# A change to a kernel

A Trainium2 kernel in Tile. Each change is traced through the code before it is run; then its result is given, and at the end why.

## The inputs

From the reference program:

~~~python
D_MODEL = 1024
BATCH = 1
SEQ = 2048
DEPTH = 1
CHUNK = 64
N_META = 16
D_MIX = D_MODEL
HEAD_DIM = 64
LRU_WIDTH = D_MIX // 4
LRU_HEADS = LRU_WIDTH // HEAD_DIM
CONV_A = 4
LRU_C = 8.0
FOX_WIDTH = D_MIX // 2
FOX_HEADS = FOX_WIDTH // HEAD_DIM
Q_BLOCK = 128
RWKV_WIDTH = D_MIX - LRU_WIDTH - FOX_WIDTH
RWKV_HEADS = RWKV_WIDTH // HEAD_DIM
W_RANK = 64
A_RANK = 64
G_RANK = 128
V_RANK = 32
GN_EPS = 64e-5
A_COLS = 2 * LRU_WIDTH
B_COLS = 3 * FOX_WIDTH + FOX_HEADS
C_COLS = 3 * RWKV_WIDTH + W_RANK + A_RANK + G_RANK
D_IN = A_COLS + B_COLS + C_COLS
C_SPLITS = (RWKV_WIDTH, 2 * RWKV_WIDTH, 3 * RWKV_WIDTH, 3 * RWKV_WIDTH + W_RANK, 3 * RWKV_WIDTH + W_RANK + A_RANK)
D_FF = 2816
CONV_F = 3
EPS = 1e-6
kernel_name = "hybrid_lru_fox_rwkv7_stream_block"
~~~

## The kernel

This version passes the check below. Parts that the changes do not touch are left out, as marked.

~~~python
from contextlib import ExitStack, nullcontext
import concourse.bass as bass
import concourse.tile as tile
from concourse import mybir
from concourse.masks import make_identity
from concourse._compat import with_exitstack
F32 = mybir.dt.float32
F32R = mybir.dt.float32r
BF16 = mybir.dt.bfloat16
I32 = mybir.dt.int32
AF = mybir.ActivationFunctionType
ALU = mybir.AluOpType
AX = mybir.AxisListType
PSUM = bass.MemoryType.PSUM
DRAM = bass.MemoryType.DRAM
P = 128
D = 1024
KD = D // P
META = 16
# ... lines 20 to 23 left out
A_ROWS = 512
C_ROWS = 1024
FF = 2816
NFF = FF // P
class Core:
    def __init__(self, tc, ctx):
# ... lines 30 to 34 left out
        self.const = ctx.enter_context(tc.tile_pool(name="const", bufs=1))
# ... lines 36 to 39 left out
    def n(self, s):
        self.uid += 1
        return f"{s}_{self.uid}"
# ... lines 43 to 54 left out
def rsqrt(nc, y, x, t):
    stt = nc.vector.scalar_tensor_tensor
    nc.vector.tensor_scalar(y.bitcast(I32), x.bitcast(I32), -0.5, RSQRT_SEED, op0=ALU.mult, op1=ALU.add)
    for _ in range(3):
        stt(t, y, -0.5, y, op0=ALU.mult, op1=ALU.mult)
        nc.vector.tensor_tensor(t, t, x, op=ALU.mult)
        stt(y, t, 1.5, y, op0=ALU.add, op1=ALU.mult)
def rstd_from(nc, v, ss, width):
    stt = nc.vector.scalar_tensor_tensor
# ... lines 64 to 67 left out
    for _ in range(3):
        stt(t, y, hx, y, op0=ALU.mult, op1=ALU.mult)
        stt(y, t, 1.5, y, op0=ALU.add, op1=ALU.mult)
# ... lines 71 to 75 left out
    nc.scalar.activation(y, sums[0], AF.Sqrt, scale=1.0 / width, bias=ms)
    nc.vector.reciprocal(y, y)
    return y
def rstd_of(core, v, src, width, junk):
    ss = v[:, 4:5]
    if core.root:
        half = width // 2
        sums = ss, v[:, 5:6]
        for i, acc in enumerate(sums):
            cs = slice(half * i, half * i + half)
            core.nc.scalar.activation(junk[:, cs], src[:, cs], AF.Square, accum_out=acc)
        return rstd_root(core, v, sums, width)
    core.nc.scalar.activation(junk, src, AF.Square, accum_out=ss)
# ... lines 89 to 93 left out
    junk = pools["st"].tile([P, D], BF16, tag="sth", name=core.n("xj"))
# ... lines 95 to 101 left out
        ps = psum.tile([P, 4, P], F32, tag="mm", name=core.n("pst"))
# ... lines 103 to 107 left out
        for hi, lo, c, r0, n in pieces:
# ... lines 109 to 116 left out
def load_parts(core, raws, src, hi, lo):
    pool, tag, bufs = raws
    raw = pool.tile(list(hi.shape), F32, tag=tag, name=core.n("raw"), bufs=bufs)
# ... lines 120 to 122 left out
def mm3(nc, out, ah, al, bh, bl, first, last, more=False):
# ... lines 124 to 129 left out
def w_in_norm(core, pools, psum, x, meta, gain, scr, part, kept=False):
    tiles = [(0, META)] + [(META + P * i, P) for i in range(SEQ // P)]
    tiles = tiles[W_IN_TILES[part] : W_IN_TILES[part + 1]]
    t0 = tiles[0][0]
    n = sum(r for _, r in tiles)
    hi, lo = (
        pools["xn"].tile([P, KD, n], F32R, tag=f"x{s}{part % 2}", name=core.n("x" + s)) for s in "hl"
# ... lines 137 to 140 left out
    if part < 2:
        for i, t in enumerate((hi, lo)):
            flat = t[:].rearrange("p k t -> p (k t)").bitcast(F32)
            place = scr["xs"][part, i, :, : KD * n]
            core.nc.sync.dma_start(*((flat, place) if kept else (place, flat)))
    at = W_IN_SPLIT.get(part, len(tiles))
    blocks = []
    for tl in (tiles[:at], tiles[at:]):
        if tl:
            a, m = tl[0][0], sum(r for _, r in tl)
            cs = slice(a - t0, a - t0 + m)
# ... lines 152 to 156 left out
def w_in_step(core, pools, psum, weights, block, kind, c0, scr):
    nc = core.nc
    wh, wl = weights
    st = pools["st"]
    t0, n, tl, hi, lo = block
    ps = psum.tile([P, 512], F32, tag="mm", name=core.n("psp"))
    for k in range(KD):
        mm3(nc, ps[:, :n], wh[:, k], wl[:, k], hi[:, k], lo[:, k], k == 0, k == KD - 1)
    if kind in ("q", "k"):
        sc = 0.125 if kind == "q" else 1.0
        r0 = c0 - (512 if kind == "q" else 1024)
        oh = st.tile([P, 512], F32R, tag="sth", name=core.n("sth"))
        ol = st.tile([P, 512], F32R, tag="sth", name=core.n("stl"))
        nc.scalar.activation(oh[:, :n], ps[:, :n], AF.Copy, scale=sc)
        nc.vector.scalar_tensor_tensor(ol[:, :n], ps[:, :n], sc, oh[:, :n], op0=ALU.mult, op1=ALU.subtract)
        nc.sync.dma_start(scr[kind + "h"][r0 : r0 + P, t0 : t0 + n], oh[:, :n].bitcast(F32))
        nc.sync.dma_start(scr[kind + "l"][r0 : r0 + P, t0 : t0 + n], ol[:, :n].bitcast(F32))
        return
    o = st.tile([P, 512], F32, tag="sth", name=core.n("stp"))
    core.evac(o[:, :n], ps[:, :n])
    if kind != "v":
        r0 = c0 if kind == "a" else c0 - 2056 + A_ROWS
        nc.sync.dma_start(scr["p"][r0 : r0 + P, PAD + t0 : PAD + t0 + n], o[:, :n])
        return
    def turn():
        r0 = c0 - 1536
        pt = psum.tile([P, 4, P], F32, tag="mm", name=core.n("psv"))
        for i, (s, rows) in enumerate(tl):
            nc.tensor.transpose(pt[:rows, i], o[:, s - t0 : s - t0 + rows], core.ident[:])
        ot = st.tile([P, 4, P], F32, tag="sth", name=core.n("stv"))
        i0 = 0
        if tl[0][1] < P:
            s, rows = tl[0]
            core.evac(ot[:rows, 0], pt[:rows, 0])
            nc.sync.dma_start(scr["v"][s : s + rows, r0 : r0 + P], ot[:rows, 0])
            i0 = 1
        m = len(tl)
        core.evac(ot[:, i0:m], pt[:, i0:m])
        s = tl[i0][0]
        nc.sync.dma_start(
            scr["v"][s : s + P * (m - i0), r0 : r0 + P].rearrange("(j p) c -> p j c", p=P), ot[:, i0:m]
        )
    return turn
# ... lines 200 to 211 stand in the diff
            nc.tensor.matmul(ps[:, :n], w[:, k], hi[:, k], start=k == 0, stop=False)
            nc.tensor.matmul(ps[:, :n], w[:, k], lo[:, k], start=False, stop=k == KD - 1)
        a = pools["st"].tile([8, 512], F32, tag="sth", name=core.n("fa"))
        nc.scalar.activation(a[:, :n], ps[32:40, :n], AF.Copy)
        o = pools["st"].tile([8, 512], F32, tag="sth", name=core.n("fo"))
        nc.vector.tensor_tensor(o[:, :n], ps[0:8, :n], a[:, :n], op=ALU.add)
        nc.sync.dma_start(scr["f"][:, t0 : t0 + n], o[:, :n])
# ... lines 219 to 221 left out
class WIn:
    def __init__(self, core, pools, psum, w_in, scr):
        self.core, self.pools, self.psum, self.w_in, self.scr = core, pools, psum, w_in, scr
        self.waiting = None
    def units(self, blocks, columns):
        for kind, c0 in columns:
            w = w_in_weights(self.core, self.pools, self.w_in, c0)
            for block in blocks:
                after = w_in_step(self.core, self.pools, self.psum, w, block, kind, c0, self.scr)
                self.end()
                self.waiting = after
# ... lines 233 to 237 left out
def scratch(tc, ctx, core):
    dr = ctx.enter_context(tc.tile_pool(name="scr", bufs=1, space=DRAM))
    scr = {
# ... lines 241 to 251 left out
        "xs": dr.tile([2, 2, P, KD * (512 + META)], F32, name="scr_xs"),
        "us": dr.tile([NFF, P, 4 * 512], F32, name="scr_us"),
        "ds": dr.tile([DOWN_PAIRS, P, 4 * 512], F32, name="scr_ds"),
    }
    for s in ("qh", "ql", "kh", "kl"):
        scr[s] = dr.tile([512, T], F32, name="scr_" + s)
    return scr
NH = 8
NKT = 17
# ... lines 261 to 275 stand in the diff
    nc.vector.memset(core.ccol[:], 0.0)
# ... lines 277 to 288 stand in the diff
    if t0 == 0:
        core.fb = core.const.tile([NH, 1], F32, name="fb")
        nc.sync.dma_start(core.fb[:], f_bias.rearrange("(h o) -> h o", o=1))
    def new(s, dt=F32):
        return pools["st"].tile([NH, 512], dt, tag="sth", name=core.n("g" + s))[:, :n]
    x = new("k")
    nc.sync.dma_start(x, scr["f"][:, t0 : t0 + n])
    a = new("r")
    nc.scalar.activation(a, x, AF.Abs, bias=core.fb[:])
    nc.scalar.activation(a, a, AF.Exp, scale=-1.0)
    nc.scalar.activation(a, a, AF.Ln, bias=1.0)
    nc.vector.tensor_scalar(x, x, core.fb[:], 0.0, op0=ALU.add, op1=ALU.min)
    nc.vector.tensor_tensor(x, x, a, op=ALU.subtract)
    o = META if t0 else 0
    call = pools["nt"].tile([NH, D], F32, tag="nt_x", name=core.n("gc"))[:, : o + n]
# ... lines 304 to 306 left out
    nc.vector.tensor_tensor_scan(
        c, core.ones_8[:].to_broadcast([NH, n]), x, core.ctail[:, META - 1 :], op0=ALU.mult, op1=ALU.add
# ... lines 309 to 311 left out
    nc.scalar.activation(ch, c, AF.Copy, scale=-1.0)
    nc.vector.scalar_tensor_tensor(cl, c, -1.0, ch, op0=ALU.mult, op1=ALU.subtract)
    nc.sync.dma_start(scr["ch"][:, t0 : t0 + n], ch.bitcast(F32))
    nc.sync.dma_start(scr["cl"][:, t0 : t0 + n], cl.bitcast(F32))
    j0, full = (t0 - o) // P, (o + n) // P
    ps = R.pe()
    for i in range(full):
        nc.tensor.transpose(ps[:, NH * i : NH * i + NH], call[:, P * i : P * i + P], core.ident[:NH, :NH])
    js = slice(j0, j0 + full)
    nc.vector.tensor_copy(core.ccol[:, js].rearrange("p j h -> p (j h)"), ps[:, : NH * full])
    if t0 + n == T:
        ps = R.pe()
        nc.tensor.transpose(ps[:META, :NH], call[:, P * full :], core.ident[:NH, :NH])
        nc.vector.tensor_copy(core.ccol[:META, NKT - 1], ps[:META, :NH])
        js = slice(j0, j0 + full + 1)
    ps = R.pe()
    w = (js.stop - js.start) * NH
    nc.tensor.matmul(
        ps[:, :w], core.ones_row[:], core.ccol[0:1, js].rearrange("p j h -> p (j h)"), start=True, stop=True
    )
    nc.vector.tensor_copy(core.cref[:, js].rearrange("p j h -> p (j h)"), ps[:, :w])
class Attn:
    ONES = 4
    def __init__(self, core, pool, psum, more, second, scr):
        self.core, self.pool, self.psum, self.more, self.second, self.scr = core, pool, psum, more, second, scr
        self.wide, self.bank, self.place = False, 0, 0
# ... lines 338 to 343 stand in the diff
            q3 = pool.tile([P, 512], F32R, tag=f"q3_{i}", name=core.n("q3"), bufs=1)
            self.fixed(q3, None, self.ONES)
            self.ring["q3"].append(q3)
            q2 = pool.tile([P, 512], F32R, tag=f"q2_{i}", name=core.n("q2"), bufs=1)
            nc.vector.memset(q2[64:128].bitcast(F32), 0.0)
            self.ring["q2"].append(q2)
# ... lines 350 to 364 left out
    def next(self, s):
        self.turn[s] = (self.turn[s] + 1) % len(self.ring[s])
        return self.ring[s][self.turn[s]]
    def t(self, shape, tag, dt=F32, bufs=2):
        return self.pool.tile(shape, dt, tag=tag, name=self.core.n(tag), bufs=bufs)
    def ps(self, tag, bufs):
        return self.psum.tile([P, 512], F32, tag=tag, name=self.core.n(tag), bufs=bufs)
    def mx(self):
        self.bank = (self.bank + 1) % (3 if self.wide else 2)
# ... lines 374 to 379 left out
        nc, scr = self.nc, self.scr
# ... lines 381 to 402 left out
    def maxima(self, h, b, keys):
        nc, core, scr = self.nc, self.core, self.scr
        k1, k2, v1 = keys
        r = slice(64 * h, 64 * h + 64)
        t0, n, ref = META + 512 * b, 512, 4 * b
# ... lines 408 to 442 left out
        ps = self.mx()
        nc.tensor.transpose(ps[:nq, :rows], sh[:rows, :nq], core.ident[:rows, :rows])
        self.shift(q2.rearrange("p (i q) -> p i q", q=P), ps[:nq, :rows])
        bias = self.t([P, NKT], "bias", bufs=self.AHEAD + 1)
# ... lines 447 to 456 left out
    def meta(self):
        nc, core, scr = self.nc, self.core, self.scr
        tt = nc.vector.tensor_tensor
# ... lines 460 to 465 left out
        for t, r0, src in ((k2, 0, "kh"), (q3, 0, "qh"), (k1, 0, "kh"), (k1, 64, "kl"), (q1, 0, "qh"), (q1, 64, "qh"), (q2, 0, "ql")):
# ... lines 467 to 472 left out
        ps = eight(self.mx(), META)
# ... lines 474 to 482 left out
        ref, col = core.cref[:META, 0], core.ccol[:META, 0]
        nc.vector.scalar_tensor_tensor(sh[:, 0], sh[:, 0], -1.0, ref, op0=ALU.mult, op1=ALU.subtract)
        tt(sh[:, 1], ref, col, op=ALU.subtract)
        ps = self.mx()
        nc.tensor.transpose(ps[:NH, :META], sh[:, 0], core.ident[:META, :META])
        self.shift(q2, ps[:NH, :META])
        ps = eight(self.mx(), META)
# ... lines 490 to 497 left out
        po, den = eight(self.mx(), 64), eight(self.mx(), 64)
# ... lines 499 to 512 left out
    def weights(self, h, b, keys, queries, fill):
        nc, core, scr = self.nc, self.core, self.scr
        k1, k2, v1 = keys
        q1, q2, bias = queries
        t0, n = META + 512 * b, 512
# ... lines 518 to 523 left out
        sums, done = {}, 0
        def group_scores(group):
            nonlocal done
            out = []
            for jj in range(0, len(group), 2):
# ... lines 529 to 532 left out
                for j, rows, c0, mw, mo in group[jj : jj + 2]:
# ... lines 534 to 541 left out
                    if mw:
                        last = nc.gpsimd.affine_select(
                            out=p[:rows, :mw], in_=p[:rows, :mw], compare_op=ALU.is_ge, fill=0.0, base=mo,
                            pattern=[[1, mw]], channel_multiplier=-1,
# ... lines 546 to 550 left out
                sums["po"] = self.psum.tile([P, 512], F32, tag="pv", name=core.n("po"), bufs=1)
# ... lines 552 to 580 left out
        def ending(po, acc):
# ... lines 582 to 607 left out
            def scale():
# ... lines 609 to 633 left out
    AHEAD = 2
    def run(self):
        ready = []
        for half, bs in enumerate(((0, 1), (2, 3))):
            if half:
                self.meta()
            for h in range(NH):
                self.wide = (half, h) >= WIDE
                keys = self.keys(h, 4 * bs[-1] + 5)
                for b in bs:
                    gen, total, out = self.maxima(h, b, keys), self.pieces(b), []
                    def fill(share, gen=gen, total=total, out=out):
# ... lines 646 to 654 left out
        for _, _, f in self.later:
            f()
def columns(core, pool, psum, vecs, name, out=None):
# ... lines 658 to 661 left out
    at = 0
    rows = pool.tile([P, 512], F32, tag="sth", name=core.n("rows"))[:, :P]
# ... lines 664 to 679 left out
                rows = pool.tile([P, 512], F32, tag="sth", name=core.n("rows"))[:, :P]
# ... lines 681 to 684 left out
CH = 64
GN_EPS = 64e-5
C0R = A_ROWS
def rwkv_consts(core, pool, psum, w):
    nc = core.nc
    c = core.const
    col = columns(
# ... lines 692 to 705 left out
    up = c.tile([P, 256], F32, name="wa_up")
    nc.sync.dma_start(up[0:64, :], w["w_up"])
    nc.sync.dma_start(up[64:128, :], w["a_up"])
    gup = c.tile([P, 256], F32, name="g_up")
# ... lines 710 to 719 left out
    ps = psum.tile([P, 512], F32, tag="ae", bufs=AE, name=core.n("psspr"))
# ... lines 721 to 752 left out
    k["st"] = c.tile([P, 2, 64], F32, name="rstate")
# ... lines 754 to 756 left out
class Rwkv:
# ... lines 758 to 762 left out
        self.core, self.pool, self.dpool, self.psum, self.epsum = core, pool, dpool, psum, epsum
        self.scr, self.k = scr, k
        self.nc = core.nc
    def t(self, shape, tag, dt=F32, bufs=1):
        return self.pool.tile(shape, dt, tag="rw_" + tag, name=self.core.n("rw" + tag), bufs=bufs)
    def ps(self):
        return self.psum.tile([P, 512], F32, tag="at", name=self.core.n("rps"), bufs=2)
    def po(self):
        return self.epsum.tile([P, 512], F32, tag="ou", name=self.core.n("ops"), bufs=1)
    def pe(self):
        return self.epsum.tile([P, 512], F32, tag="ae", name=self.core.n("eps"), bufs=AE)
    def raw(self, row, c0, c1):
        raw = self.t([P, 2, 260], "raw", bufs=2)[:, :, : c1 - c0]
        self.nc.sync.dma_start(raw, self.scr["p"][row : row + 2 * P, c0:c1].rearrange("(p r) t -> r p t", p=2))
        return raw
    def mixed(self, row, col, c0, n, outs):
        nc, k = self.nc, self.k
        raw = self.raw(C0R + row, c0 - 1, c0 + n)
        v = lambda t: t.rearrange("p (c t) -> p c t", t=CH)
        for p, out in enumerate(outs):
            cc = slice(col + p, col + p + 1)
            nc.scalar.activation(out, v(raw[:, p, 1:]), AF.Copy, scale=k["omu"][:, cc])
            nc.vector.scalar_tensor_tensor(out, v(raw[:, p, :n]), k["mu"][:, cc], out, op0=ALU.mult, op1=ALU.add)
    def block(self, b):
        nch = 4 if b < 8 else 1
        n = CH * nch
        m2 = 2 * nch
        c0 = PAD + self.start(b)
        nc, k = self.nc, self.k
        tt = nc.vector.tensor_tensor
        stt = nc.vector.scalar_tensor_tensor
# ... lines 794 to 819 stand in the diff
            nc.scalar.activation(half(sq, p), half(kt, p), AF.Square, scale=pcol("k_k", p))
        ps = self.pe()
        for p in range(2):
            nc.tensor.matmul(ps[:4, :n], k["gat"][:, p], flat(half(sq, p)), start=p == 0, stop=p == 1)
        bk = self.t([P, m2, 2, CH], "bk")
        ks2, kinv, ktmp = bk[:4, :nch, 0], bk[:4, :nch, 1], bk[:4, nch:, 0]
        nc.vector.tensor_scalar(
            ks2, ps[:4, :n].rearrange("p (c t) -> p c t", t=CH), 1e-24, None, op0=ALU.max
# ... lines 828 to 830 left out
        nc.vector.tensor_tensor_scan(
            flat(cs), k["rst"][:, : 2 * n], flat(sig), 0.0, op0=ALU.mult, op1=ALU.add
        )
        tt(sig, cs, sig, op=ALU.subtract)
        e2, e3 = sig, cs
        nc.scalar.activation(e1, cs, AF.Exp, scale=-KAPPA)
        nc.scalar.activation(e2, sig, AF.Exp, scale=-KAPPA)
        nc.scalar.activation(e3, cs, AF.Exp, scale=KAPPA)
        kp = sq
        for p in range(2):
            nc.scalar.activation(half(kp, p), half(av, p), AF.Identity, scale=pcol("k_a_h", p), bias=pcol("oka", p))
        tt(kp[:], kt[:], kp[:], op=ALU.mult)
        for p in range(2):
            ps = self.pe()
            nc.tensor.matmul(ps[:, :n], k["spr"][:, p], kinv, start=True, stop=True)
            stt(flat(half(kt, p)), flat(half(kt, p)), pcol("k_k", p), ps[:, :n], op0=ALU.mult, op1=ALU.mult)
        kk = kt[:]
        stt(av, av, 1.0, kk, op0=ALU.add, op1=ALU.mult)
        r = self.t([P, m2, CH], "r")
        self.mixed(0, 0, c0, n, [half(r, 0), half(r, 1)])
        rav = self.t([P, m2, 3, CH], "rav", bufs=2)
        self.mixed(512, 4, c0, n, [half(rav, p)[:, :, 2] for p in range(2)])
        tt(rav[:, :, 0], r[:], e1, op=ALU.mult)
        tt(rav[:, :, 1], kk, e2, op=ALU.mult)
        stt(bk[:, :, 0], av, -0.5, e3, op0=ALU.mult, op1=ALU.mult)
# ... lines 856 to 862 stand in the diff
            nc.tensor.matmul(ps[:, :n], k["bones"][:], flat(half(kp, p)), start=True, stop=True)
            tt(half(bon, p), ps[:, :n].rearrange("p (c t) -> p c t", t=CH), half(rav, p)[:, :, 2], op=ALU.mult)
        yield
        yield from self.chunks(b, nch, sg, rav, bk, wc, bon)
    def chunks(self, b, nch, sg, rav, bk, wc, bon):
        nc, k, core = self.nc, self.k, self.core
        tt = nc.vector.tensor_tensor
        m2 = 2 * nch
        ni = 2 * m2
        sc = self.t([P, ni, 192], "sc", bufs=2)
        w3 = self.t([P, ni, P], "w3", bufs=2)
        mask = k["mask"][:].rearrange("p (o t) -> p o t", o=1)
        for c0 in range(0, m2, 4):
            m = min(4, m2 - c0)
            pss = [self.pe().rearrange("p (i t) -> p i t", t=P) for _ in range(2)]
            for i in range(m):
                for h, ps in enumerate(pss):
                    hs = slice(64 * h, 64 * h + 64)
                    nc.tensor.matmul(
                        ps[:, i], bk[hs, c0 + i].rearrange("p a t -> p (a t)"),
                        rav[hs, c0 + i, 0:2].rearrange("p a t -> p (a t)"), start=True, stop=True,
                    )
            for h, ps in enumerate(pss):
                tt(
                    sc[:, 2 * c0 + h : 2 * (c0 + m) : 2, 64:192], ps[:, :m], mask.to_broadcast([P, m, P]),
# ... lines 888 to 929 left out
        xu = self.t([P, 4, ni, 32], "xu")
# ... lines 931 to 996 left out
        gt, rp = self.t([P, m2, CH], "gt"), rav[:, :, 0]
# ... lines 998 to 1001 left out
        for c in range(0, m2, 4):
            m = min(4, m2 - c)
# ... lines 1004 to 1009 left out
            tt(rp[:, c : c + m], ps[:, :m, 64:128], rav[:, c : c + m, 0], op=ALU.add)
        st = self.t([P, nch + 1, 2, 64], "st")
        nc.vector.tensor_copy(st[:, 0], k["st"][:])
        gain = self.po().rearrange("p (c a t) -> p c a t", a=2, t=64)
        for c in range(nch):
            for h in range(2):
                for p in range(2):
                    j = 2 * (p * nch + c) + h
                    nc.tensor.matmul(
                        gain[64 * h : 64 * h + 64, c, p], sc[:, j, 0:64], w3[:, j, 0:64],
                        start=c == 0 and p == 0, stop=False, skip_group_check=True,
                    )
        for c in range(nch):
            for h in range(2):
                hs = slice(64 * h, 64 * h + 64)
                for p in range(2):
                    nc.tensor.matmul(
                        gain[hs, c, p], gt[hs, p * nch + c], st[hs, c, p], start=False, stop=True,
                        skip_group_check=True,
                    )
            nc.vector.tensor_copy(st[:, c + 1], gain[:, c])
        nc.vector.tensor_copy(k["st"][:], st[:, nch])
# ... lines 1032 to 1046 stand in the diff
            for kind in range(2):
                for p in range(2):
                    for c in range(nch):
                        q, u = divmod(c, 2)
                        pc = p * nch + c
                        j = 2 * pc + h
                        dst = ps[64 * u : 64 * u + 64, q, p]
                        if kind == 0:
                            nc.tensor.matmul(
                                dst, rp[hs, pc], st[hs, c, p], start=p == 0 and q == 0, stop=False,
                                skip_group_check=True,
                            )
                        else:
# ... lines 1060 to 1095 stand in the diff
        )
        yield
def lru_consts(core, pool, psum, w):
    nc = core.nc
    c = core.const
    col = columns(
        core, pool, psum,
# ... lines 1103 to 1105 left out
    k = {"conv_w": col[:, 0:8], "conv_b": col[:, 8:10], "ga_b": col[:, 10:12], "gx_b": col[:, 12:14]}
    lam = col[:, 14:16]
    for g in ("ga_w", "gx_w"):
        t = c.tile([P, 2, P], F32, name="lru_" + g)
        nc.vector.memset(t[:], 0.0)
        for h in range(4):
            hs = slice(64 * (h % 2), 64 * (h % 2) + 64)
            nc.sync.dma_start(t[hs, h // 2, hs], w[g][h])
        k[g] = t
    v = pool.tile([P, 512], F32, tag="sth", name="lruv")[:, :12].rearrange("p (a b) -> p a b", b=2)
    e, s, s2, acc, t, pos = (v[:, i] for i in range(6))
    nc.scalar.activation(e, lam, AF.Abs)
    nc.scalar.activation(e, e, AF.Exp, scale=-1.0)
# ... lines 1119 to 1137 left out
def lru_block(core, R, scr, k, b):
    nc = core.nc
    t0 = max(0, Rwkv.start(b))
    n = min(T, Rwkv.start(b + 1)) - t0
    c0 = PAD + t0
    tt = nc.vector.tensor_tensor
    stt = nc.vector.scalar_tensor_tensor
    for p in range(2):
        pc = slice(p, p + 1)
        u, r, g, al = (R.t([P, 256], "l" + s)[:, :n] for s in "urga")
        def load(row, c0, c1):
            raw = R.t([P, 260], "lraw")[:, : c1 - c0]
# ... lines 1150 to 1153 left out
        raw = load(0, c0 - 3, c0 + n)
# ... lines 1155 to 1160 left out
        ps = R.pe()
# ... lines 1162 to 1166 left out
        nc.scalar.activation(r, r, AF.Tanh, scale=0.5)
        nc.scalar.activation(al, al, AF.Exp)
        stt(r, r, 1.0, al, op0=ALU.add, op1=ALU.mult)
        stt(g, g, 1.0, u, op0=ALU.add, op1=ALU.mult)
        yield
        nc.scalar.activation(al, r, AF.Exp, scale=k["rate"][:, 0, pc])
        nc.scalar.activation(r, r, AF.Tanh, scale=k["rate"][:, 1, pc])
        tt(u, al, al, op=ALU.mult)
        stt(r, u, 1.0, r, op0=ALU.add, op1=ALU.mult)
        nc.vector.tensor_scalar(r, r, 1e-34, None, op0=ALU.max)
        nc.scalar.activation(r, r, AF.Sqrt)
        stt(g, g, 0.5, r, op0=ALU.mult, op1=ALU.mult)
# ... lines 1179 to 1183 left out
        tt(y, y, ya, op=ALU.mult)
        nc.scalar.activation(y, y, AF.Tanh, scale=0.7978845608028654)
        stt(y, y, 1.0, ya, op0=ALU.add, op1=ALU.mult)
        stt(u, u, 0.5, y, op0=ALU.mult, op1=ALU.mult)
        nc.sync.dma_start(scr["mix"][P * p : P * p + P, t0 : t0 + n], u)
        yield
class Banks:
    def __init__(self, core, pools):
        self.core, self.pools, self.wide, self.turn = core, pools, False, -1
    def next(self):
        if not self.wide:
            pool, tag, n = self.pools[-2]
        else:
            self.turn += 1
            ring = [p for p in self.pools for _ in range(p[2])]
            pool, tag, n = ring[self.turn % len(ring)]
        return pool.tile([P, 512], F32, tag=tag, name=self.core.n("pswo"), bufs=n)
# ... lines 1201 to 1207 left out
def w_out_tile(core, pool, psum, scr, w, x, meta, gain, s, rows, v):
    nc = core.nc
    wh, wl = w
    mh = pool.tile([P, KD, P], F32R, tag="mh", name=core.n("mh"))
    ml = pool.tile([P, KD, P], F32R, tag="ml", name=core.n("ml"))
    mixed = scr["mix"][:, s : s + rows].rearrange("(k p) t -> p k t", p=P)
# ... lines 1214 to 1217 left out
    for c in range(2):
        ps = psum.next()
        cs = slice(512 * c, 512 * c + 512)
# ... lines 1221 to 1227 left out
def add_normed(core, pool, halves, rows, gain, x, junk):
# ... lines 1229 to 1233 left out
    if core.root:
        r1 = rstd_root(core, v[:rows], (s0, s1), D)
    else:
        nc.vector.tensor_tensor(s0, s0, s1, op=ALU.add)
        r1 = rstd_from(nc, v[:rows], s0, D)
    for c in range(2):
        cs = slice(512 * c, 512 * c + 512)
# ... lines 1241 to 1243 left out
HALO = 2
FFN_TILES = [(0, HALO)] + [(HALO + P * i, P) for i in range(SEQ // P)]
FBLK = 342
FN = FBLK + HALO
# ... lines 1248 to 1254 left out
def ffn_norm(core, pool, psum, scr, s, rows, rs, gain, quarters, sup):
    nc = core.nc
    xt = pool.tile([P, D], F32, tag="nt_x", name=core.n("xt"))
    t0 = s + META - HALO
    nc.sync.dma_start(xt[:rows], scr["h"][t0 : t0 + rows, :])
    nc.vector.scalar_tensor_tensor(xt[:rows], xt[:rows], rs[:rows], gain[:rows], op0=ALU.mult, op1=ALU.mult)
    for half in range(2):
        ps = psum.tile([P, 4, P], F32, tag="mm", name=core.n("pst"))
# ... lines 1263 to 1265 left out
        for i, blk in enumerate("ab"):
            b0 = FBLK * (2 * sup + i)
# ... lines 1268 to 1271 left out
def ffn_quarters(core, pool, sup):
    t = pool.tile([P, len(QUARTERS), HK, FN], F32, tag="q", name=core.n("q"))
    q = {s: t[:, i] for i, s in enumerate(QUARTERS)}
    used = SEQ + HALO - FBLK * (2 * sup + 1)
# ... lines 1276 to 1279 left out
def ffn_sums(core, q, after=nullcontext):
    q["t3"] = q["b0"]
    for k in range(HK):
        for o, x, y in (("t1", "b0", "a0"), ("t2", "b1", "t1"), ("t3", "b1", "b0"), ("t4", "a1", "t2")):
            with after():
                core.nc.gpsimd.tensor_tensor(q[o][:, k], q[x][:, k], q[y][:, k], op=ALU.subtract)
            yield
def split(core, hi, lo, src, eng=None):
    core.nc.scalar.activation(hi, src, AF.Copy)
    (eng or core.nc.vector).tensor_tensor(lo, src, hi, op=ALU.subtract)
def ffn_operand(core, pools, q, i):
    core.slot = (getattr(core, "slot", -1) + 1) % len(pools)
    t = pools[core.slot].tile([P, 2, HK, FN], F32R, tag="xo", name=core.n("xo"))
# ... lines 1293 to 1299 stand in the diff
        for c in (0, 256):
            t = pool.tile([P, 4, 256], F32, tag="us", name=core.n("ds"), bufs=1)
            for i in range(2):
                nc.sync.dma_start(
                    t[:, 2 * i : 2 * i + 2],
# ... lines 1305 to 1314 stand in the diff
          "s3": ("g0", "v0", ALU.subtract)}
class UpWeights:
    def __init__(self, core, raws, ring, w_up, scr, j, sup):
        self.core, self.raws, self.ring, self.w_up, self.scr, self.j = core, raws, ring, w_up, scr, j
        self.own = sup == 0
        self.raw = {s: self.load(s) for s in ("g0", "v0", "v1", "g1")} if self.own else {}
    def new(self):
        return self.raws.tile([P, HK, P], F32, tag="uq", name=self.core.n("uq"))
    def load(self, s):
        raw, j = self.new(), self.j
        if s in SUMS:
            src = self.kept(s)
        else:
            r0, c0 = 512 * int(s[1]), FF * (s[0] == "v") + P * j
            src = self.w_up[r0 : r0 + 512, c0 : c0 + P].rearrange("(k p) c -> p k c", p=P)
        self.core.nc.sync.dma_start(raw[:], src)
        return raw
    def kept(self, s):
        a = 512 * SUMS.index(s)
        return self.scr["us"][self.j, :, a : a + 512].rearrange("p (k c) -> p k c", c=P)
    def operand(self, i):
        core, s = self.core, OPERANDS[i][0]
        if not self.own:
            raw = self.load(s)
        elif s in SUMS:
            x, y, op = SUM_OF[s]
            raw = self.raw[s] = self.raw["v0"] if s == "s3" else self.new()
            core.nc.gpsimd.tensor_tensor(raw[:], self.raw[x][:], self.raw[y][:], op=op)
            core.nc.sync.dma_start(self.kept(s), raw[:])
        else:
            raw = self.raw[s]
# ... lines 1346 to 1353 left out
DOWN_FROM = 14
DOWN_RAWS = 8
UWA, UWB, XO, UY, RAWS = 4, 6, 8, 6, 10
def ffn_up(core, raws, ring, pool, banks, w_up, cw, scr, between, tokens):
    nc = core.nc
    tt, stt = nc.vector.tensor_tensor, nc.vector.scalar_tensor_tensor
# ... lines 1360 to 1374 left out
        core.pooled = nc.gpsimd.tensor_tensor(v[:, :n], g[:, :n], v[:, :n], op=ALU.mult)
        nc.sync.dma_start(scr["ff"][P * j : P * j + P, b0 : b0 + n], v[:, :n])
    for at, (sup, j) in enumerate(units):
# ... lines 1378 to 1381 left out
        more = at + 1 < len(units)
        if more:
            ahead = UpWeights(core, raws, ring, w_up, scr, *units[at + 1][::-1])
        ws_next, bank = [], {}
        turn ^= 1
        for i, (name, (_, _, at_)) in enumerate(PRODUCTS.items()):
            w, x = ws[i], xs[i]
            first = at_ not in bank
            if first:
                bank[at_] = banks[turn].tile([P, 512], F32, tag="up", name=core.n("psu"))[:, :FN]
# ... lines 1392 to 1430 left out
def down_operands(core, raw, slot, w_down, scr, k):
    out = []
    for i, (_, s) in enumerate(DOWN_PRODUCTS.values()):
# ... lines 1434 to 1437 left out
        else:
            r0, c0 = P * (2 * k + int(s[1])), 512 * (s[0] == "r")
# ... lines 1440 to 1445 left out
class Down:
    def __init__(self, core, spool, fpool, epool, psum, scr, gain, out):
        self.core, self.spool, self.fpool, self.epool, self.psum = core, spool, fpool, epool, psum
        self.scr, self.gain, self.out = scr, gain, out
    def side(self, k, pair):
        core, nc = self.core, self.core.nc
# ... lines 1452 to 1454 left out
        if k == DOWN_PAIRS:
            fo = self.fpool.tile([P, 2, 4, P], F32R, tag="fo", name=core.n("fo"))
            split(core, fo[:, 0], fo[:, 1], u[:, 0:4])
            return {s: (fo[:, 0, i], fo[:, 1, i]) for i, s in enumerate(("b0", "a0", "b1", "a1"))}
        tt = nc.gpsimd.tensor_tensor
        b0, a0, b1, a1, s1, s2, s3, s4 = (u[:, i] for i in range(8))
        tt(s1, b0, b1, op=ALU.add)
        tt(s2, s1, a0, op=ALU.subtract)
        tt(s3, a0, b0, op=ALU.subtract)
        tt(s4, a1, s2, op=ALU.subtract)
        fo = self.fpool.tile([P, 2, 7, P], F32R, tag="fo", name=core.n("fo"))
        split(core, fo[:, 0], fo[:, 1], u[:, 1:8])
        return {s: (fo[:, 0, i], fo[:, 1, i]) for i, s in enumerate(DOWN_SIDE)}
    def bank(self):
        return self.psum.tile([P, 512], F32, tag="dn", name=self.core.n("psd"))
    def pair(self, pair, ks, weights, rest=None):
        core, nc = self.core, self.core.nc
        ps = {s: self.bank() for s in DOWN_PRODUCTS}
# ... lines 1473 to 1488 left out
        tt = nc.vector.tensor_tensor
# ... lines 1490 to 1493 left out
        tt(ra, u2, rb, op=ALU.add)
        tt(rb, rb, lb, op=ALU.add)
        tt(lb, lb, u2, op=ALU.add)
        tt(rb, rb, u2, op=ALU.add)
        for i, row in enumerate(((lb, rb), (la, ra)) if rest else ()):
            t0 = P * (2 * pair + i)
# ... lines 1500 to 1507 left out
    def first(self, pair, ks, weights):
        nc = self.core.nc
        for i, halves in zip((1, 0), self.pair(pair, ks, weights)):
            t0 = P * (2 * pair + i)
            for c, y in enumerate(halves):
                nc.sync.dma_start(self.scr["part"][t0 : t0 + P, 512 * c : 512 * c + 512], y)
    def second(self, pair, ks, weights, rest):
        core, nc = self.core, self.core.nc
        a, b, junk = self.pair(pair, ks, weights, rest)
        for i, halves in ((1, a), (0, b)):
            t0 = P * (2 * pair + i)
# ... lines 1519 to 1554 left out
        for i, _ in enumerate(R.block(b)):
# ... lines 1556 to 1566 left out
def hybrid_block_kernel(ctx: ExitStack, tc: tile.TileContext, args, out):
    a = {s: v[0] if s != "meta_tokens" else v for s, v in args.items()}
    nc = tc.nc
    core = Core(tc, ctx)
    scr = scratch(tc, ctx, core)
    x, meta = a["x"], a["meta_tokens"]
    out = out[0]
    base = core.const
    def run(gen):
        for _ in gen:
            pass
    def pool(es, name, bufs, **kw):
        return es.enter_context(tc.tile_pool(name=name, bufs=bufs, **kw))
    right = {"side": "right"}
    early = {"reuse_waits": "tile"}
# ... lines 1582 to 1587 left out
    with ExitStack() as p1:
        core.const = pool(p1, "const1", 1)
# ... lines 1590 to 1593 left out
        rp = pool(rec, "rp", 1, **right)
        with ExitStack() as p1a:
            ps_mm = pool(p1a, "ps_mm", 5 - AE, space=PSUM)
            g_pre = spread(pool(p1a, "gpre", 1), a["norm_mix_pre"], "g_pre")
            pools = {"xn": pool(p1a, "xn", 1), "nt": pool(p1a, "nt", 3), "w": pool(p1a, "w", 2), "st": pool(p1a, "st", 3)}
            win = WIn(core, pools, ps_mm, a["w_in"], scr)
            norm = lambda part, kept=False: w_in_norm(core, pools, ps_mm, x, meta, g_pre, scr, part, kept)
            beside = Beside(PACE)
            def emit(units, count=None):
                for i, _ in enumerate(units):
# ... lines 1604 to 1606 left out
            def gate(part):
                run(w_in_gate(core, pools, ps_mm, a["w_in"], blocks[part], scr))
                for blk in blocks[part]:
                    gate_block(core, pools, R, a["fox_f_bias"], scr, blk[2])
            ca = lambda part: win.units(blocks[part], CA)
            kvq = lambda part: win.units(blocks[part], KVQ)
            recur = lambda part: beside.add(recurrences(R, lk, scr, part))
            blocks = [norm(0)]
            zeros = pools["st"].tile([P, PAD], F32, tag="sth", name="zeros")
            nc.vector.memset(zeros[:], 0.0)
            for r in range(0, A_ROWS + C_ROWS, P):
# ... lines 1618 to 1624 stand in the diff
                    s[5:]: (v.rearrange("h d -> (h d)") if s == "rwkv_r_k" else v)
                    for s, v in a.items() if s.startswith("rwkv_")
                },
            )
            lk = lru_consts(
                core, pools["st"], ps_ae,
                {
# ... lines 1632 to 1636 left out
            R = Rwkv(core, rp, dp, ps_rw, ps_ae, scr, rk)
# ... lines 1638 to 1641 left out
            columns(core, pools["st"], ps_ae, [a["ffn_conv"].rearrange("i (r p) -> (i r) p", p=P)], "", cw)
# ... lines 1643 to 1667 left out
    with ExitStack() as p3:
        ps_n = pool(p3, "ps_n", 2, space=PSUM, **early)
        ps_f = [pool(p3, "ps_f0", 3, space=PSUM, **early)]
        np_ = pool(p3, "np", 3, **early)
        tmp = pool(p3, "tmp", RAWS, **early)
        g_fpre = spread(pool(p3, "gf", 1, **early), a["norm_ffn_pre"], "g_fpre")
        uw = [pool(p3, "uw0", UWA, **early)] * UWA
        xo = [pool(p3, f"xo{i}", 1, **early) for i in range(3)]
        tiles = [
            [(i, f, r) for i, (f, r) in enumerate(FFN_TILES) if f < FBLK * 2 * s + FBLK + FN and f + r > FBLK * 2 * s]
            for s in range(SUPERS)
        ]
        rs = {}
        with p2:
            ps_wo.append(pool(p2, "ps_wo2", 1, space=PSUM, **right))
            banks = Banks(core, [(ps_f[0], "up", 3), (ps_wo[0], "wo", 2), (ps_wo[1], "wo", 1)])
# ... lines 1684 to 1688 left out
            for i, (f, rows) in enumerate(FFN_TILES):
                with tc.issue_after(at.steps[-2].ins) if i in HELD else nullcontext():
                    _, rs[i] = w_out_tile(
                        core, wp, banks, scr, w, x, meta, g_post, f + META - HALO, rows, rsv[:, 6 * i : 6 * i + 6]
                    )
                banks.wide = core.root = i >= LATE - 1
                if i >= LATE and todo:
                    q, f, rows = todo.pop(0)
                    ffn_norm(core, np_, ps_n, scr, f, rows, rs[q], g_fpre, quarters[0], 0)
                    if not todo:
                        run(ffn_sums(core, quarters[0]))
        ps_f.append(pool(p3, "ps_f1", 3, space=PSUM, **early))
# ... lines 1701 to 1711 stand in the diff
                todo[:] = tiles[sup]
            elif j == 1:
                kept = qp.tile([P, DOWN_KEPT, 2, 512], F32R, tag="q", name=core.n("qd"))
                down.extend(kept[:, i] for i in range(DOWN_KEPT))
            elif sup == SUPERS:
                if j == DOWN_FROM:
                    raw = lambda: tmp.tile([P, 512], F32, tag="uq", name=core.n("raw"))[:]
                    ws.append(down_operands(core, raw, lambda: down.pop(0), a["ffn_down"], scr, 0))
            elif todo:
                q, f, rows = todo.pop(0)
                ffn_norm(core, np_, ps_n, scr, f, rows, rs[q], g_fpre, quarters[sup], sup)
                if not todo:
                    sums.append(ffn_sums(core, quarters[sup], lambda: tc.issue_after(core.pooled.ins)))
            else:
                for _ in range(2):
                    next(sums[-1], None)
        ffn_up(
            core, tmp, uw, up, ps_f, a["ffn_up"], cw, scr, between,
            lambda sup, i: ffn_operand(core, xo, quarters[sup], i),
        )
    with ExitStack() as p4:
        ps_d = pool(p4, "ps_d", 8, space=PSUM, **early)
        dpf = pool(p4, "dpf", 2, **early)
        dpe = pool(p4, "dpe0", 1, **early)
        g_fpost = dpe.tile([P, D], F32, tag="gain", name="g_fpost")
        dpo = pool(p4, "dpo", 2, **early)
        dpe = [dpe] * 2 + [pool(p4, "dpe1", 1, **early)] * 3
        dwn = pool(p4, "dwn", 1, **early)
        ring = [pool(p4, f"dw{i}", n, **early) for i, n in enumerate(DOWN_SLOTS[:2])]
        dwr = pool(p4, "dwr", DOWN_RAWS, **early)
# ... lines 1742 to 1748 left out
        def prepare(k):
            raw = lambda: dwr.tile([P, 512], F32, tag="dq", name=core.n("raw"))[:]
# ... lines 1751 to 1793 left out
~~~

## The check

Each version is built for the chip and then run in the instruction-level simulator with its race detector on. The run must end, and the outputs must be finite and agree with the reference within bounds. A version can fail by a data race, a semaphore race, a deadlock, NaN or inf, wrong values, a read of memory that it has not written, or a refusal by the build. The simulator fills memory that was never written with NaN and refuses most reads of bytes that still belong to an earlier tile. Tile gives a tile its slot at its first write; tiles of one tag take their slots in the order in which the code first writes them, while other ready work may be reordered; a deadlock over slots is found when the kernel is built.

## Change 1, to the kernel above

~~~diff
--- before.py
+++ after.py
@@ -200,12 +200,12 @@
 def w_in_gate(core, pools, psum, w_in, blocks, scr):
     nc = core.nc
     c0 = 2048
-    raw = pools["w"].tile([P, KD, 8], F32, tag="fraw", name=core.n("fraw"), bufs=1)
-    nc.sync.dma_start(raw[:], w_in[:, c0 : c0 + 8].rearrange("(k p) c -> p k c", p=P))
+    raw = pools["st"].tile([P, 512], F32, tag="sth", name=core.n("fraw"))[:, : KD * 8].rearrange("p (k c) -> p k c", c=8)
+    nc.sync.dma_start(raw, w_in[:, c0 : c0 + 8].rearrange("(k p) c -> p k c", p=P))
     w = pools["w"].tile([P, KD, P], F32R, tag="wh", name=core.n("fw"))
     nc.vector.memset(w[:].bitcast(F32), 0.0)
-    nc.scalar.activation(w[:, :, 0:8], raw[:], AF.Copy)
-    nc.vector.tensor_tensor(w[:, :, 32:40], raw[:], w[:, :, 0:8], op=ALU.subtract)
+    nc.scalar.activation(w[:, :, 0:8], raw, AF.Copy)
+    nc.vector.tensor_tensor(w[:, :, 32:40], raw, w[:, :, 0:8], op=ALU.subtract)
     for t0, n, tl, hi, lo in blocks:
         ps = psum.tile([P, 512], F32, tag="mm", name=core.n("psf"))
         for k in range(KD):
@@ -261,15 +261,9 @@
 NEG = -1e30
 KHALF = META + 8 * P
 MAX_CUTS = [0, 400, 912, 1424, 1936, 2064]
-def attn_consts(core):
+def gate_consts(core):
     nc = core.nc
     c = core.const
-    core.future = c.tile([P, P], F32, name="future")
-    nc.gpsimd.memset(core.future[:], 0.0)
-    nc.gpsimd.affine_select(
-        out=core.future[:], in_=core.future[:], compare_op=ALU.is_ge, fill=NEG, base=0,
-        pattern=[[-1, P]], channel_multiplier=1,
-    )
     core.ones_row = c.tile([1, P], F32, name="ones_row")
     nc.vector.memset(core.ones_row[:], 1.0)
     core.ccol = c.tile([P, NKT, NH], F32, name="ccol")
@@ -277,12 +271,20 @@
     core.cref = c.tile([P, NKT, NH], F32, name="cref")
     core.ctail = c.tile([NH, META], F32, name="ctail")
     nc.vector.memset(core.ctail[:], 0.0)
-    core.ones_col = c.tile([P, 1], F32R, name="ones_col")
-    nc.vector.memset(core.ones_col[:].bitcast(F32), 1.0)
-    core.ones_64 = c.tile([META, 64], F32, name="ones_64")
-    nc.vector.memset(core.ones_64[:], 1.0)
     core.ones_8 = c.tile([NH, 1], F32, name="ones_8")
     nc.vector.memset(core.ones_8[:], 1.0)
+def attn_consts(core, pool):
+    nc = core.nc
+    core.future = pool.tile([P, P], F32, name="future", bufs=1)
+    nc.gpsimd.memset(core.future[:], 0.0)
+    nc.gpsimd.affine_select(
+        out=core.future[:], in_=core.future[:], compare_op=ALU.is_ge, fill=NEG, base=0,
+        pattern=[[-1, P]], channel_multiplier=1,
+    )
+    core.ones_col = pool.tile([P, 1], F32R, name="ones_col", bufs=1)
+    nc.vector.memset(core.ones_col[:].bitcast(F32), 1.0)
+    core.ones_64 = pool.tile([META, 64], F32, name="ones_64", bufs=1)
+    nc.vector.memset(core.ones_64[:], 1.0)
 def gate_block(core, pools, R, f_bias, scr, tl):
     nc = core.nc
     t0, n = tl[0][0], sum(r for _, r in tl)
@@ -338,6 +340,7 @@
         nc = self.nc = core.nc
         self.clock, self.later, self.serial, self.added = 0, [], 0, 0
         self.pending, self.loads, self.steps = None, [], []
+        attn_consts(core, pool)
         self.turn = {"k": 1, "q2": 0, "q3": 0}
         self.ring = {s: [] for s in self.turn}
         for i in range(self.AHEAD + 1):
@@ -794,26 +797,26 @@
         flat = lambda t: t.rearrange("p c t -> p (c t)")
         half = lambda t, p: t[:, p * nch : (p + 1) * nch]
         pcol = lambda s, p: k[s][:, p : p + 1]
-        wa = self.t([P, nch, CH], "wa")
+        e = self.t([P, 4, m2, CH], "e")
+        sig, cs, e1, av = (e[:, i] for i in range(4))
+        wa = e1[:, :nch]
         sg = self.t([P, nch, CH], "sg", bufs=3)
-        self.mixed(768, 6, c0, n, [wa[:], sg[:]])
+        self.mixed(768, 6, c0, n, [wa, sg[:]])
         nc.scalar.activation(wa[0:64], wa[0:64], AF.Tanh)
         nc.scalar.activation(sg[:], sg[:], AF.Tanh, scale=0.5)
         nc.gpsimd.tensor_scalar(sg[:], sg[:], 0.5, 0.5, op0=ALU.mult, op1=ALU.add)
         kt = self.t([P, m2, CH], "k")
         self.mixed(256, 2, c0, n, [half(kt, 0), half(kt, 1)])
-        e = self.t([P, 4, m2, CH], "e")
-        sig, cs, e1, av = (e[:, i] for i in range(4))
         for p in range(2):
             cs_ = slice(P * p, P * p + P)
             ps = self.pe()
-            nc.tensor.matmul(ps[:, :n], k["up"][0:64, cs_], flat(wa[:])[0:64], start=True, stop=True)
+            nc.tensor.matmul(ps[:, :n], k["up"][0:64, cs_], flat(wa)[0:64], start=True, stop=True)
             nc.scalar.activation(flat(half(sig, p)), ps[:, :n], AF.Tanh, scale=0.5, bias=pcol("w0_h", p))
         nc.gpsimd.tensor_scalar(sig, sig, 0.5, 0.5, op0=ALU.mult, op1=ALU.add)
         for p in range(2):
             cs_ = slice(P * p, P * p + P)
             ps = self.pe()
-            nc.tensor.matmul(ps[:, :n], k["up"][64:128, cs_], flat(wa[:])[64:128], start=True, stop=True)
+            nc.tensor.matmul(ps[:, :n], k["up"][64:128, cs_], flat(wa)[64:128], start=True, stop=True)
             nc.scalar.activation(flat(half(av, p)), ps[:, :n], AF.Tanh, scale=0.5, bias=pcol("a0_h", p))
         sq = self.t([P, m2, CH], "sq")
         for p in range(2):
@@ -856,7 +859,7 @@
         tt(bk[:, :, 1], kp[:], e3, op=ALU.mult)
         wc = self.t([P, m2, 1], "wc", bufs=2)
         nc.vector.tensor_copy(wc[:], e1[:, :, CH - 1 : CH])
-        bon = self.t([P, m2, CH], "bon", bufs=2)
+        bon = self.t([P, m2, CH], "bon", bufs=3)
         for p in range(2):
             stt(half(kp, p), half(kp, p), pcol("r_k", p), half(r, p), op0=ALU.mult, op1=ALU.mult)
             ps = self.pe()
@@ -1032,15 +1035,15 @@
         yield
         ntl = -(-nch // 2)
         R_ = min(P, CH * nch)
-        og = w3 if nch == 4 else self.t([P, 16, P], "xu")
-        osq, od = (
-            og[:R_, i : i + 4 * ntl, 64:128].rearrange("p (q a h) t -> p q a h t", a=2, h=2) for i in (0, 8)
-        )
-        on = og[:R_, 0:4].rearrange("p j t -> p (j t)")[:, : 256 * ntl].rearrange("p (q a t) -> p q a t", a=2, t=P)
-        fo = og[:, 8:12].rearrange("p j t -> p (j t)")[:, : 2 * CH * nch].rearrange("p (a t) -> p a t", a=2)
-        sm = self.t([P, 4, ntl * 2, 2], "gsm")
+        if nch == 4:
+            od, osq = (rav[:R_, :, i] for i in (1, 2))
+        else:
+            spare = self.t([P, 16, P], "xu")
+            od, osq = (spare[:R_, i : i + 4 * ntl, 0:64] for i in (0, 8))
+        on = st[:R_].rearrange("p c a t -> p (c a t)")[:, : 256 * ntl].rearrange("p (q a t) -> p q a t", a=2, t=P)
+        sm = self.t([P, 4, 4 * ntl], "gsm")
         mean, ss, r1, t0 = (sm[:R_, i] for i in range(4))
-        v4 = lambda t: t.rearrange("p q a h t -> p (q a) h t")
+        col = lambda t: t.rearrange("p (j o) -> p j o", o=1)
         for h in range(2):
             hs = slice(64 * h, 64 * h + 64)
             ps = self.po()[:, : P * ntl].rearrange("p (q a t) -> p q a t", a=2, t=64)
@@ -1060,36 +1063,37 @@
                             nc.tensor.matmul(
                                 dst, sc[:, j, 64:128], w3[:, j, 0:64], start=False, stop=True, skip_group_check=True
                             )
-            mh = mean[:, :, h : h + 1]
+            js = slice(2 * ntl * h, 2 * ntl * (h + 1))
             pv = ps[:R_].rearrange("p q a t -> p (q a) t")
-            nc.vector.tensor_reduce(mh, pv, axis=AX.X, op=ALU.add)
-            nc.vector.tensor_scalar(mh, mh, 1.0 / 64, None, op0=ALU.mult)
-            tt(v4(od)[:, :, h], pv, mh.to_broadcast([R_, 2 * ntl, 64]), op=ALU.subtract)
+            nc.vector.tensor_reduce(col(mean[:, js]), pv, axis=AX.X, op=ALU.add)
+            nc.vector.tensor_scalar(mean[:, js], mean[:, js], 1.0 / 64, None, op0=ALU.mult)
+            tt(od[:, js], pv, col(mean[:, js]).to_broadcast([R_, 2 * ntl, 64]), op=ALU.subtract)
         nc.scalar.activation(osq, od, AF.Square)
-        nc.vector.tensor_reduce(ss, v4(osq), axis=AX.X, op=ALU.add)
+        nc.vector.tensor_reduce(col(ss), osq, axis=AX.X, op=ALU.add)
         nc.vector.tensor_scalar(ss, ss, 1.0 / 64, GN_EPS, op0=ALU.mult, op1=ALU.add)
         rsqrt(nc, r1, ss, t0)
-        r14 = r1.rearrange("p q (h o) -> p q h o", o=1).to_broadcast([R_, 2 * ntl, 2, 64])
-        tt(on.rearrange("p q a (h t) -> p (q a) h t", h=2), v4(od), r14, op=ALU.mult)
+        tt(
+            on.rearrange("p q a (h t) -> p h (q a) t", h=2), od.rearrange("p (h j) t -> p h j t", h=2),
+            r1.rearrange("p (h j o) -> p h j o", h=2, o=1).to_broadcast([R_, 2, 2 * ntl, 64]), op=ALU.mult,
+        )
         yield
         n = CH * nch
         a = CH - META if b == 0 else 0
+        fo = bon[:].rearrange("p (a c) t -> p a (c t)", a=2)
         for p in range(2):
             ps = self.po()
-            pg = ps[:, 256:512]
+            pg = ps[:, 256 : 256 + n]
             for q in range(ntl):
                 nc.tensor.transpose(
                     ps[:, P * q : P * q + R_], on[:, q, p], core.ident[:R_, :R_]
                 )
             nc.tensor.matmul(
-                pg[:, :n], k["gup"][:, P * p : P * p + P], sg[:].rearrange("p c t -> p (c t)"), start=True, stop=True
+                pg, k["gup"][:, P * p : P * p + P], sg[:].rearrange("p c t -> p (c t)"), start=True, stop=True
             )
-            nc.scalar.activation(
-                fo[:, p], ps[:, :n], AF.Identity,
-                scale=k["ln_w"][:, p : p + 1], bias=k["ln_b"][:, p : p + 1],
-            )
-            tt(fo[:, p], fo[:, p], bon[:, p * nch : (p + 1) * nch].rearrange("p c t -> p (c t)"), op=ALU.add)
-            tt(fo[:, p], fo[:, p], pg[:, :n], op=ALU.mult)
+            pcol = lambda s: k[s][:, p : p + 1]
+            stt = nc.vector.scalar_tensor_tensor
+            stt(fo[:, p], ps[:, :n], pcol("ln_w"), fo[:, p], op0=ALU.mult, op1=ALU.add)
+            stt(fo[:, p], fo[:, p], pcol("ln_b"), pg, op0=ALU.add, op1=ALU.mult)
         t0 = self.start(b) + a
         nc.sync.dma_start(
             self.scr["mix"][768:1024, t0 : t0 + n - a].rearrange("(p r) t -> r p t", r=P), fo[:, :, a:n]
@@ -1293,7 +1297,7 @@
     split(core, t[:, 0], t[:, 1], q[OPERANDS[i][1]])
     return t
 SUMS = ("s2", "s4", "s3", "s1")
-def weight_sums(core, pool, w_down, scr):
+def weight_sums(core, pool, w_down, scr, after):
     nc = core.nc
     sub = lambda o, x, y: nc.gpsimd.tensor_tensor(o, x, y, op=ALU.subtract)
     for k in range(DOWN_PAIRS):
@@ -1305,10 +1309,11 @@
                     w_down[P * (2 * k + i) : P * (2 * k + i + 1), :].rearrange("p (h c) -> p h c", h=2)[:, :, c : c + 256],
                 )
             l0, r0, l1, r1 = (t[:, i] for i in range(4))
-            sub(l0, r0, l0)
-            sub(r0, r1, r0)
-            sub(r1, r1, l0)
-            sub(l1, l1, r1)
+            with after():
+                sub(l0, r0, l0)
+                sub(r0, r1, r0)
+                sub(r1, r1, l0)
+                sub(l1, l1, r1)
             nc.sync.dma_start(scr["ds"][k].rearrange("p (s c) -> p s c", s=4)[:, :, c : c + 256], t[:])
             yield
 SUM_OF = {"s1": ("v0", "v1", ALU.add), "s2": ("s1", "g0", ALU.subtract), "s4": ("g1", "s2", ALU.subtract),
@@ -1618,7 +1623,7 @@
                 nc.gpsimd.dma_start(scr["p"][r : r + P, 0:PAD], zeros[:])
             units = ca(0)
             emit(units, 6)
-            attn_consts(core)
+            gate_consts(core)
             rk = rwkv_consts(
                 core, pools["st"], ps_ae,
                 {
@@ -1701,11 +1706,12 @@
         uw += [pool(p3, "uw1", UWB, **early)] * UWB
         xo += [pool(p3, f"xo{i}", 1, **early) for i in range(3, XO)]
         up = pool(p3, "up", 2, **early)
-        more_sums = weight_sums(core, pool(p3, "us", 1, **early), a["ffn_down"], scr)
+        more_sums = weight_sums(core, pool(p3, "us", 1, **early), a["ffn_down"], scr, lambda: tc.issue_after(core.pooled.ins))
         sums, ws, down = [iter(())], [], []
         def between(sup, j):
-            if sup == 1 or j == NFF - 1:
-                next(more_sums, None)
+            if sup == 2 and j < DOWN_FROM:
+                for _ in range(2):
+                    next(more_sums, None)
             sup += 1
             if j == 1 and sup < SUPERS:
                 quarters[sup] = ffn_quarters(core, qp, sup)
~~~

### Trace

1. Hunks, in order.
 - `w_in_gate`: `raw` moves from tag `fraw` of pool `w` to a 64-column view of a `[P, 512]` tile of ring `sth` (3 slots).
 - `attn_consts` splits. `gate_consts` keeps `ones_row`, `ccol`, `cref`, `ctail`, `ones_8`; `future`, `ones_col`, `ones_64` go to the pool of `Attn`.
 - `Attn.__init__` calls `attn_consts(core, pool)`.
 - `Rwkv.block`: `wa` becomes `e1[:, :nch]`, and `e` is allocated earlier.
 - `bon` gets 3 buffers.
 - `chunks`: `od`/`osq` move from `w3` to `rav` planes 1 and 2 (or `xu`), `on` moves into `st`, `fo` into `bon`; statistics are laid out (h, q, a); the ending becomes two fused VectorE operations.
 - `weight_sums` takes `after`, and its pacing in `between` moves to `sup == 2`, two steps per call.
 - The call site uses `gate_consts(core)`.

2. `w_in_gate`. KD * 8 = 64 columns, viewed as `[P, 8, 8]`, match the DMA source and `w[:, :, 0:8]`. The DMA writes every byte that the Copy and the subtract read. Could a delayed `turn` of a "v" unit, still holding its `o` in `sth`, starve the ring? With such a tile held, the unchanged sequence already takes `fa` and `fo`, then another `sth` tile (`x = new("k")` in `gate_block`, or the next block's `fa`). `raw` has both readers emitted before `fa`. The new tile adds no later reader, so no new cycle.

3. Split constants. `gate_block` uses `ones_8`, `ctail`, `ccol`, `cref`, `ones_row`; all remain in `gate_consts`, called where `attn_consts` stood. `future`, `ones_col` and `ones_64` are written in `Attn.__init__` before any printed method of `Attn` runs. No printed line outside `Attn` reads them; their actual reads lie in lines left out. The names differ, so they do not share a slot. The memsets use the same dtypes and bitcasts as before.

4. `wa` inside `e1`. For nch = 4, `e` is `[P, 4, 8, 64]` and `wa` is `e[:, 2, 0:4]`, 256 contiguous elements, so `flat(wa)` merges cleanly. For nch = 1, `wa` is `e[:, 2, 0:1]`, 64 elements. Does anything overwrite it before its last read? The two matmul loops read `flat(wa)[0:64]` and `flat(wa)[64:128]`; between them only `sig` (plane 0) and `av` (plane 3) are written. The first printed write of `e1` is `nc.scalar.activation(e1, cs, AF.Exp, scale=-KAPPA)`, after both loops, and Tile orders it behind the PE reads. Tag `e` has one slot; the previous block's last printed readers (`wc` copy, `bk` products) precede its `yield`, so the earlier allocation waits only on earlier work.

5. `od`/`osq` for nch = 4: m2 = 8, ntl = 2, R_ = 128. `rav[:128, :, 1]` is `[128, 8, 64]`, and 4 * ntl = 8 rows are needed. Are planes 1 and 2 still live? The last matmuls read `rp` (plane 0), `st`, `sc[:, j, 64:128]` and `w3[:, j, 0:64]`. `od` for h = 0 is written before the matmuls of h = 1, but those read plane 0 only. Earlier readers of planes 1 and 2 come first in the program and are ordered as WAR. For block 8, nch = 1, ntl = 1, R_ = 64: `spare[:64, 0:4, 0:64]` and `spare[:64, 8:12, 0:64]` are disjoint, and the `xu` tile shape is the one used before. Nothing live is destroyed.

6. Statistics. For h = 0, `js` = 0:4 with ntl = 2; for h = 1, 4:8. `pv` is `[128, 4, 64]` in (q, a) order and so is `od[:, js]`. Both halves are written before `osq`, `ss` and `r1` run over all eight entries. `gsm` still holds 4 * 4 * ntl values. With ntl = 1, `js` is 0:2 and 2:4 of four. No unwritten entry is read.

7. `on` in `st`. `st` holds (nch + 1) * 128 elements: 640 against 512 needed for nch = 4, 256 against 256 for nch = 1. Is a state still read after `on` overwrites it? `k["st"]` is copied from `st[:, nch]` earlier, and the kind-0 matmuls for both heads precede the normalising `tt`. The output view is (h, (q a), t) with steps 64, 128, 1; `od` and `r1` are split (h, j) in the same order. The element for q, a, h lands at column 64h + t of `on[:, q, a]`, which is the channel order the transpose expects. Every column is filled: 2 * 2ntl * 64 = 256 ntl. The operands keep three free dimensions, like the replaced `tt`. The next block takes the single `st` slot only after this block's transposes, which come first in the printed generator.

8. `fo` in `bon`. `bon` is `[P, 2*nch, 64]`; `(a c) t -> a (c t)` puts pair p at `half(bon, p)`, as written earlier. The old value was ((ps * ln_w + ln_b) + bon) * pg. The new pair gives (ps * ln_w + bon), then (that + ln_b) * pg: the same up to rounding. Each operation has one PSUM tensor input, `ps` or `pg`, as the Trainium skill's PSUM page requires for VectorE (a second would read as zeros). Outputs alias an input at the identical address, not shifted. The closure `pcol` is called within its own trip, so p is current. `pg = ps[:, 256 : 256 + n]` ends at 512. The matmul into `pg` clears bits of the bank but not data, so the transposed half survives. The output DMA then reads `bon`, whose slot is held until it finishes.

9. Space. `bon` adds 8 * 64 * 4 = 2048 bytes and `wa` removes 1024, so the recurrence pool grows by 1024; `fraw` removes 256, and the three constants move out of `const1` (512 + 256 + 4 = 772). While these pools coexist with the input phase the net is −4 bytes before padding. The attention pool grows by roughly what `const1` lost. No full total can be formed, and growth is negligible.

10. `weight_sums` count. FF / P = 22 blocks give at most 11 pairs, each yielding twice: at most 22 steps. The new pacing gives 2 * 14 = 28 for j = 0..13, if `between` is called once per unit (the call is left out). Does a reader of `scr["ds"]` come first? The earliest printed `down_operands` is at `j == DOWN_FROM` = 14 with incremented `sup == SUPERS`, i.e. three supers of 684 tokens, so sup 2. All 22 steps are emitted by j = 10, and even a missing first trip leaves 26. The DRAM write precedes the read and Tile tracks it.

11. `after()`. The lambda reads `core.pooled` on entry; by sup 2 earlier units have set it, and `ffn_sums` uses the same form. Both ends are on GpSimd, the edge points from new to older work, and no `yield` lies inside the `with`. The single `us` slot is reused behind its own store, also older work. The edge closes no cycle.

12. Weighing. No fault was found. The riskiest new access is the write of `od` into `rav` between the two heads' matmuls; the printed operands `rp[hs, pc]` and `w3[:, j, 0:64]` close it. Remaining doubt is in unprinted uses of the moved constants and in pool padding. The forecast is a pass.

Verdict before the run: it passes the check (chance of passing: 88 in 100).

### Result

The version passed the check.

## Why change 1 passed

A near version failed with a data race:

~~~text
PsumBankConflict: PSUM bank conflict (core 0): PE WRITE(ops_256_2028) and the earlier PE WRITE(ops_256_2028) both use PSUM bank 5, partitions 0-31, and nothing orders them: the earlier instruction is PE instruction #1118 and engine PE is only synchronized with PE instructions through #1107. PSUM collision: two Tensor Engine matmuls from different row tiles (stationary operands at SBUF partitions 0 and 64, tiling mode 64x64) write the same PSUM bank quadrant (partitions 0-63 and 0-63) without ordering. The PE array runs different row tiles of one tiling mode concurrently; on trn2 this is NRT error 1004 (PSUM_COLLISION) at 4 or more fp32 columns per matmul and silently wrong sums at 1-2 column [cut]
~~~

From that version to this one (the hunks that bear on the fault; one other is left out):

~~~diff
--- before.py
+++ after.py
@@ -1036,13 +1036,16 @@
         ntl = -(-nch // 2)
         R_ = min(P, CH * nch)
-        w = 128 * ntl
-        od = st[:R_].rearrange("p c a t -> p (c a t)")[:, : 2 * w].rearrange("p (j h t) -> p j h t", h=2, t=64)
-        on = st[:R_].rearrange("p c a t -> p (c a t)")[:, : 2 * w].rearrange("p (q a t) -> p q a t", a=2, t=P)
-        sm = self.t([P, 4, 2 * ntl * 2], "gsm")
-        mean, ss, r1, t0 = (sm[:R_, i, : 4 * ntl] for i in range(4))
-        bank = self.po()
+        if nch == 4:
+            od, osq = (rav[:R_, :, i] for i in (1, 2))
+        else:
+            spare = self.t([P, 16, P], "xu")
+            od, osq = (spare[:R_, i : i + 4 * ntl, 0:64] for i in (0, 8))
+        on = st[:R_].rearrange("p c a t -> p (c a t)")[:, : 256 * ntl].rearrange("p (q a t) -> p q a t", a=2, t=P)
+        sm = self.t([P, 4, 4 * ntl], "gsm")
+        mean, ss, r1, t0 = (sm[:R_, i] for i in range(4))
+        col = lambda t: t.rearrange("p (j o) -> p j o", o=1)
         for h in range(2):
             hs = slice(64 * h, 64 * h + 64)
-            ps = bank[:, h * w : h * w + w].rearrange("p (q a t) -> p q a t", a=2, t=64)
+            ps = self.po()[:, : P * ntl].rearrange("p (q a t) -> p q a t", a=2, t=64)
             for kind in range(2):
                 for p in range(2):
@@ -1061,19 +1064,17 @@
                                 dst, sc[:, j, 64:128], w3[:, j, 0:64], start=False, stop=True, skip_group_check=True
                             )
-        pv = bank[:R_, : 2 * w].rearrange("p (h j t) -> p h j t", h=2, t=64)
-        mh = mean.rearrange("p (h j) -> p h j", h=2)
-        nc.vector.tensor_reduce(mh, pv, axis=AX.X, op=ALU.add)
-        nc.vector.tensor_scalar(mean, mean, 1.0 / 64, None, op0=ALU.mult)
-        tt(
-            od.rearrange("p j h t -> p h j t"), pv,
-            mh.rearrange("p h (j o) -> p h j o", o=1).to_broadcast([R_, 2, 2 * ntl, 64]), op=ALU.subtract,
-        )
-        sq = bank[:R_, : 2 * w].rearrange("p (j t) -> p j t", t=64)
-        nc.scalar.activation(sq, od.rearrange("p j h t -> p (j h) t"), AF.Square)
-        nc.vector.tensor_reduce(ss, sq, axis=AX.X, op=ALU.add)
+            js = slice(2 * ntl * h, 2 * ntl * (h + 1))
+            pv = ps[:R_].rearrange("p q a t -> p (q a) t")
+            nc.vector.tensor_reduce(col(mean[:, js]), pv, axis=AX.X, op=ALU.add)
+            nc.vector.tensor_scalar(mean[:, js], mean[:, js], 1.0 / 64, None, op0=ALU.mult)
+            tt(od[:, js], pv, col(mean[:, js]).to_broadcast([R_, 2 * ntl, 64]), op=ALU.subtract)
+        nc.scalar.activation(osq, od, AF.Square)
+        nc.vector.tensor_reduce(col(ss), osq, axis=AX.X, op=ALU.add)
         nc.vector.tensor_scalar(ss, ss, 1.0 / 64, GN_EPS, op0=ALU.mult, op1=ALU.add)
         rsqrt(nc, r1, ss, t0)
-        flat = od.rearrange("p j h t -> p (j h) t")
-        tt(flat, flat, r1.rearrange("p (j o) -> p j o", o=1).to_broadcast([R_, 4 * ntl, 64]), op=ALU.mult)
+        tt(
+            on.rearrange("p q a (h t) -> p h (q a) t", h=2), od.rearrange("p (h j) t -> p h j t", h=2),
+            r1.rearrange("p (h j o) -> p h j o", h=2, o=1).to_broadcast([R_, 2, 2 * ntl, 64]), op=ALU.mult,
+        )
         yield
         n = CH * nch
~~~

The likeliest break is in the two heads' matmuls in `chunks`. Head 0 uses `rp[hs, pc]` and `st[hs, c, p]` at SBUF partitions 0-63, head 1 at 64-127, and both heads write the same PSUM partitions through `ps[64 * u : 64 * u + 64, q, p]`. These are different row tiles. The Trainium skill's PSUM page says that software must order their writes to one bank.

The order comes from `ps = self.po()[:, : P * ntl]` inside the head loop. `po` has `bufs=1`, so head 1 gets the slot only after head 0's `tensor_reduce` and subtraction, rewritten by this change but still inside the loop, have read it. Those reads wait for head 0's matmuls, so PE waits for their completion.

The near version took `bank = self.po()` once and gave the heads disjoint columns, with the reads after the loop. No reader then stood between the heads. The message names the `ops` tile, bank 5, row tiles at partitions 0 and 64 and tiling mode 64x64. The pair is likely a kind-0 matmul of each head. Disjoint columns do not help, because the rule goes by bank and quadrant. The `od`, `on` and `fo` reuse also holds, since the last printed read of the old contents comes before the overwriting operation or, for `fo`, in that operation itself at the same address.

On a chip. No chip run of this version is shown, and a pass in the simulator leaves that open.

The trace in hindsight. The forecast was right. Steps 5, 7 and 8 carry it: planes 1 and 2 of `rav`, `st` and `bon` are overwritten only where no later operation needs their old values. Step 5 notes that `od` for h = 0 is written before head 1's matmuls, but does not draw the PSUM consequence, the two row tiles meeting in one bank. Step 12 therefore names a lesser access as the riskiest.

Recounted: step 9's 2048 − 1024 − 256 − 772 = −4 bytes, and step 10's 28 calls against at most 22, done by j = 10. Steps 2, 3 and 10 lean on left-out lines (delayed `turn` timing, reads of the moved constants, the caller of `between`). The pass settles those doubts for the check.

To carry over. When a change moves a PSUM tile request or its reads across a loop whose matmuls take operands from different row tiles of one tiling mode and write the same bank and quadrant, check that a read of the bank, or else a wait or an explicit drain, still orders one row tile's writes before the next. Disjoint columns of one bank do not replace that order.
